# A change to a kernel

A Trainium2 kernel in Tile. Each change is traced through the code before it is run; then its result is given, and at the end why.

## The inputs

From the reference program:

~~~python
D_MODEL = 1024
BATCH = 1
SEQ = 512
DEPTH = 2
RET_HEADS = 4
RET_DK = 256
RET_DV = 512
RET_CHUNK = 128
ROPE_BASE = 10000.0
GN_EPS = 1e-5
NSA_HEADS = 16
NSA_KV_GROUPS = 2
NSA_HD = 64
CMP_LEN = 32
CMP_STRIDE = 16
CMP_HIDDEN = 256
SEL_BLOCK = 64
SEL_TOPK = 8
WINDOW = 512
NSA_Q_BLOCK = 64
FORCED_SCORE = 1e4
REL_BUCKETS = 32
REL_MAX_DIST = 128
FFN_HIDDEN = -(-8 * D_MODEL // (3 * 256)) * 256
EPS = 1e-6
NEG_INF = -1e30
SPLIT_SIZES = (RET_HEADS * RET_DK, RET_HEADS * RET_DK, RET_HEADS * RET_DV, RET_HEADS * RET_DV,
               NSA_HEADS * NSA_HD, 6 * NSA_KV_GROUPS * NSA_HD, 3 * NSA_HEADS, D_MODEL, D_MODEL)
C_IN = sum(SPLIT_SIZES)
kernel_name = "hybrid_retnet_nsa_gated_block"
_drawn_inputs = setup_inputs
def setup_inputs(seed: int = 0) -> dict:
    key = jax.random.key(seed)
    ks = jax.random.split(key, 20)
    nrm = lambda k, shape, fan: jax.random.normal(k, shape, jnp.float32) * (fan ** -0.5)
    gain = lambda k, shape: 1.0 + 0.01 * jax.random.normal(k, shape, jnp.float32)
    L = DEPTH
    return {
        "x": jax.random.normal(ks[0], (BATCH, SEQ, D_MODEL), jnp.float32),
        "norm_mix_g": gain(ks[1], (L, D_MODEL)),
        "w_in": nrm(ks[2], (L, D_MODEL, C_IN), D_MODEL),
        "cmp_pos_k": 0.02 * jax.random.normal(ks[3], (L, CMP_LEN, NSA_HD), jnp.float32),
        "cmp_pos_v": 0.02 * jax.random.normal(ks[4], (L, CMP_LEN, NSA_HD), jnp.float32),
        "cmp_w1_k": nrm(ks[5], (L, CMP_LEN * NSA_HD, CMP_HIDDEN), CMP_LEN * NSA_HD),
        "cmp_w2_k": nrm(ks[6], (L, CMP_HIDDEN, NSA_HD), CMP_HIDDEN),
        "cmp_w1_v": nrm(ks[7], (L, CMP_LEN * NSA_HD, CMP_HIDDEN), CMP_LEN * NSA_HD),
        "cmp_w2_v": nrm(ks[8], (L, CMP_HIDDEN, NSA_HD), CMP_HIDDEN),
        "w_o_ret": nrm(ks[9], (L, RET_HEADS * RET_DV, D_MODEL), RET_HEADS * RET_DV),
        "w_o_nsa": nrm(ks[10], (L, NSA_HEADS * NSA_HD, D_MODEL), NSA_HEADS * NSA_HD),
        "w_out": nrm(ks[11], (L, D_MODEL, D_MODEL), D_MODEL),
        "norm_ffn_g": gain(ks[12], (L, D_MODEL)),
        "w_ffn_in": nrm(ks[13], (L, D_MODEL, 2 * FFN_HIDDEN), D_MODEL),
        "w_ffn_out": nrm(ks[14], (L, FFN_HIDDEN, D_MODEL), FFN_HIDDEN),
        "rel_bias": 0.2 * jax.random.normal(ks[15], (REL_BUCKETS, NSA_HEADS), jnp.float32),
        "norm_final_g": gain(ks[16], (D_MODEL,)),
    }
def setup_inputs(seed=0):
    import zlib
    import numpy as np
    out = dict(_drawn_inputs(seed))
    spreads = {}
    factors = {'norm_mix_g': 5.105,
     'cmp_pos_k': 8.0,
     'cmp_pos_v': 8.0,
     'norm_ffn_g': 5.503,
     'norm_final_g': 5.71}
    for name, (base, spread) in spreads.items():
        noise = np.random.default_rng([zlib.crc32(name.encode()), seed]).standard_normal(out[name].shape)
        drawn = base * np.exp(spread * noise) if base else spread * noise
        out[name] = __import__('jax').numpy.asarray(drawn.astype(out[name].dtype))
    for name, factor in factors.items():
        out[name] = (out[name] * factor).astype(out[name].dtype)
    return out
~~~

## The kernel

This version passes the check below. Parts that the changes do not touch are left out, as marked.

~~~python
import math
from contextlib import ExitStack
import numpy as np
import concourse.bass as bass
from concourse import mybir
F32 = mybir.dt.float32
F32R = mybir.dt.float32r
AF = mybir.ActivationFunctionType
ALU = mybir.AluOpType
AX = mybir.AxisListType
P = 128
T = 512
D = 1024
NT = T // P
KD = D // P
DEPTH = 2
C_QR, C_KR, C_VR, C_GR, C_QN, C_KV, C_GATE, C_MA, C_MB = 0, 1024, 2048, 4096, 6144, 7168, 7936, 7984, 9008
HR = 4
HN = 16
NCMP = 31
FFN = 2816
HT = FFN // P
# ... lines 23 to 25 left out
class Builder:
# ... lines 27 to 31 left out
        self.sb = ep(name="sb", bufs=NSLOT)
        self.sm = ep(name="sm", bufs=6)
        self.wp = ep(name="wp", bufs=3)
        self.ps = ep(name="ps", bufs=2, space=bass.MemoryType.PSUM)
        self.turn, self.cycle = 0, CYCLE
        self.dr = ep(name="dr", bufs=1, space=bass.MemoryType.DRAM)
    def nm(self, s):
        self.uid += 1
        return f"{s}_{self.uid}"
    def u(self, s, dt=F32, w=512):
        return self.sb.tile([P, w], dt, tag="u", name=self.nm(s))
# ... lines 43 to 46 left out
    def tile(self, tag, bufs, dt=F32, w=512):
        return self.sb.tile([P, w], dt, tag=tag, name=self.nm(tag), bufs=bufs)
    def small(self, s, w, dt=F32, bufs=6):
        return self.sm.tile([P, w], dt, tag=f"s_{s}", name=self.nm(s), bufs=bufs)
    def bank(self, tag):
        return self.ps.tile([P, 512], F32, tag=tag, name=self.nm(tag), bufs=BANKS[tag])
    def mm(self):
        self.turn += 1
        return self.bank(self.cycle[self.turn % len(self.cycle)])
    def tp(self):
        return self.bank("t")
    def const(self, s, shape, dt=F32):
        return self.cst.tile(shape, dt, tag=s, name=s)
    def split(self, hi, lo, src, eng=None):
        self.nc.scalar.activation(hi, src, AF.Copy)
        (eng or self.nc.vector).tensor_sub(lo, src, hi.bitcast(F32))
# ... lines 63 to 99 stand in the diff
    def setup(self):
        nc, a = self.nc, self.a
        self.ident = self.const("ident", [P, P])
        nc.gpsimd.dma_start(self.ident, a["c_ident"])
        rows = self.u("rows", w=P)
        def load_rows():
            for l in range(DEPTH):
                nc.sync.dma_start(rows[l * 8 : l * 8 + 8], a["norm_mix_g"][l].rearrange("(k p) -> k p", p=P))
                nc.sync.dma_start(rows[16 + l * 8 : 24 + l * 8], a["norm_ffn_g"][l].rearrange("(k p) -> k p", p=P))
            nc.sync.dma_start(rows[32:40], a["norm_final_g"].rearrange("(k p) -> k p", p=P))
# ... lines 110 to 112 left out
        for hf in range(2):
            for t in range(NT):
                xt = self.u("xnat")
                nc.sync.dma_start(xt, a["x"][0, t * P : (t + 1) * P, hf * 512 : (hf + 1) * 512])
                self.xnat.append(xt)
            if hf == 0:
                load_rows()
        ps = self.tp()
        nc.tensor.transpose(ps[:, :104], rows[:104, :], self.ident[:104, :104])
        self.cols = self.const("cols", [P, 104])
# ... lines 123 to 129 stand in the diff
        nc.vector.memset(self.mhalf, -0.5)
        self.ones = self.const("ones", [P, 1])
        nc.vector.memset(self.ones, 1.0)
        self.rb = self.const("rb", [P, T])
        self.rstd = self.const("rstd", [P, NT])
        self.hrstd = self.const("hrstd", [P, NT])
        self.cosr = self.const("cosr", [P, T])
# ... lines 137 to 140 left out
        self.xs = self.dr.tile([KD, P, T], F32, tag="xs", name="xs")
        self.gs = self.dr.tile([2 * KD, P, T], F32, tag="gs", name="gs")
# ... lines 143 to 154 left out
        ps = self.mm()
# ... lines 156 to 167 left out
    def make_h(self, src, col):
        hi, lo = self.u("hh", F32R), self.u("hl", F32R)
        self.split_scaled(hi, lo, src, col)
        return hi, lo
    def acc_sq(self, acc, src):
        sq = self.u("sq")
# ... lines 174 to 178 left out
    def norm_stats(self, acc=None, ss=None):
        nc = self.nc
        if ss is None:
# ... lines 182 to 184 left out
            ss = ps[:, :NT]
# ... lines 186 to 188 left out
    def norm_bcast(self):
        nc = self.nc
        rep = self.u("rep")
        nc.vector.tensor_copy(rep.rearrange("p (t c) -> p t c", c=P),
                              self.rstd[:, :, None].broadcast_to([P, NT, P]))
        ps = self.tp()
        for t in range(NT):
            nc.tensor.matmul(ps[:, t * P : (t + 1) * P], rep[:, t * P : (t + 1) * P], self.ident, start=True, stop=True)
        nc.scalar.activation(self.rb, ps, AF.Copy)
    def start_x(self):
        nc = self.nc
        h = []
        ss = self.small("ss", 2 * NT)
        for k in range(KD):
            if k % 4 == 0:
                for t in range(NT):
                    junk = self.u("junk")
                    xn = self.xnat[k + t]
                    nc.vector.tensor_tensor_reduce(junk, xn, xn, 1.0, 0.0, ALU.mult, ALU.add, ss[:, k + t : k + t + 1])
            ps = self.mm() if k % 2 else self.tp()
            for t in range(NT):
                nc.tensor.transpose(ps[:, t * P : (t + 1) * P], self.xnat[4 * (k // 4) + t][:, (k % 4) * P : (k % 4 + 1) * P],
                                    self.ident)
            h.append(self.make_h(ps, self.gmix[0][:, k : k + 1]))
            xt = self.u("xt")
            nc.scalar.activation(xt, ps, AF.Copy)
            ST(nc).dma_start(self.xs[k], xt)
        def stats():
            s2 = self.small("s2", NT)
            nc.vector.tensor_add(s2, ss[:, :NT], ss[:, NT:])
            self.norm_stats(ss=s2)
# ... lines 220 to 241 stand in the diff
            kd, kh = self.u("kd"), self.u("kh", F32R)
            nc.vector.tensor_tensor(kd, ps, self.rb, ALU.mult)
            lo, hi = slice(0, 64), slice(64, P)
            self.split(ks[0][lo, br], ks[0][hi, br], kd[lo])
            self.split(kh[hi], ks[1][hi, br], kd[hi])
            nc.scalar.activation(ks[1][lo, br], kd[hi], AF.Copy)
        vs = [self.sb.tile([P, 4, 2, 64], F32R, tag="u", name=self.nm("vs")) for _ in range(NT)]
        gate = self.sb.tile([P, NT, HN, 3], F32, tag="gate", name=self.nm("gate"), bufs=1)
        pss = [self.bank(b) for b in "aaoo"]
        for half in range(2):
            wv = self.chunk([(lambda v: v[:, :, 0:P], view(C_KV + 384, P, half * 4, 4)),
                             (lambda v: v[:, :, P : 256 + 48], view(C_KV + 640, P + 48, half * 4, 4))], 4, 304, "k")
            for t in range(NT):
                ts = slice(t * P, (t + 1) * P)
# ... lines 256 to 260 left out
        for t in range(NT):
            src = pss[t][:, :256].rearrange("p (b d) -> p b d", d=64)
# ... lines 263 to 269 left out
    def compress(self, l, kind, ps):
# ... lines 271 to 274 left out
        for g in range(2):
            src = ps[g * 64 : g * 64 + 64].rearrange("p (t q) -> p q t", q=2)
            for q in range(2):
                nc.vector.tensor_tensor(z[q * 64 : q * 64 + 64, g], src[:, q], rbv[q * 64 : q * 64 + 64, q], ALU.mult)
        xs = []
        for r0 in range(0, 16, 7):
            rn = min(7, 16 - r0)
            xa, xh, xl = self.u("xa"), self.tile("p", NPB, F32R), self.tile("p" if kind == "k" else "pt", NPB if kind == "k" else NPT, F32R)
            xv = xa.rearrange("p (r g n) -> p r g n", g=2, n=32)
            nc.gpsimd.memset(xa, 0.0)
            for g in range(2):
                rows = z[:, g, r0 : r0 + 1]
                blocks = bass.AP(rows.tensor, rows.offset, [rows.ap[0], [1, rn], [8, NCMP]])
                nc.vector.tensor_tensor(xv[:, :rn, g, :NCMP], blocks,
                                        self.pos[kind][l][:, r0 : r0 + rn, None].broadcast_to([P, rn, NCMP]), ALU.add)
# ... lines 290 to 296 stand in the diff
                w = self.wcols(w1, r, 8, 0, 256, "k", C1[kind](nc))
# ... lines 298 to 303 stand in the diff
        nc.scalar.activation(x[rows], hid[rows, :256], AF.Copy)
        nc.scalar.activation(y[rows], hid[rows, :256], AF.Square)
        nc.vector.tensor_scalar(y[rows], y[rows], 0.044715, 1.0, ALU.mult, ALU.add)
        nc.vector.tensor_tensor(y[rows], y[rows], x[rows], ALU.mult)
        nc.scalar.activation(y[rows], y[rows], AF.Tanh, scale=GELU_C)
        nc.vector.scalar_tensor_tensor(y[rows], y[rows], 1.0, x[rows], ALU.add, ALU.mult)
        yield
        pt = self.tp()
        for c in range(2):
            nc.tensor.transpose(pt[:, c * 64 : c * 64 + 64], y[rows, c * P : (c + 1) * P], self.ident[rows, :64])
        w2 = self.a[f"cmp_w2_{kind}"][l].rearrange("(c p) d -> p c d", p=P)
        po = self.tp()
        if kind == "k":
# ... lines 317 to 324 left out
            for g in range(2):
                dst = self.kcz[g][:, 96:128]
                src = po[:, g * 32 : g * 32 + 32]
                nc.scalar.activation(dst, src, AF.Copy)
                nc.vector.tensor_sub(dst[64:128], src[64:128], dst[64:128].bitcast(F32))
        else:
# ... lines 331 to 340 left out
            for g in range(2):
                vc = self.sb.tile([P, P], F32R, tag=f"vc{g}", name=self.nm("vc"), bufs=1)
                src = po[:, g * 64 : g * 64 + 64]
                nc.scalar.activation(vc[:, :64], src, AF.Copy)
                nc.vector.tensor_sub(vc[:, 64:], src, vc[:, :64].bitcast(F32))
                self.vc.append(vc)
    def nsa_q(self, l, h, quad, qs, eng=None):
        nc, w = self.nc, self.a["w_in"][l]
# ... lines 349 to 360 stand in the diff
            for g in range(2):
                hi, lo = self.u("qh", F32R), self.u("ql", F32R)
                r, o = (slice(x * 64, x * 64 + 64) for x in (g, 1 - g))
                self.split(hi[r], lo[r], d[r])
                for x, e in ((hi, DUP[0]), (lo, DUP[1])):
                    src = x[r].bitcast(F32)
                    if e == "a":
                        nc.scalar.activation(x[o], src, AF.Copy)
                    else:
                        (nc.vector if e == "v" else nc.gpsimd).tensor_copy(x[o], src)
                qs.append((hi, lo))
            yield
    def nsa_cmp(self, quad, qs, heads, pc):
        nc = self.nc
        ps = self.mm()
# ... lines 376 to 382 left out
        pt = self.tp()
# ... lines 384 to 390 left out
        for i in range(NT):
            n = min(NCMP, 7 + 8 * i)
            x0 = 415 - P * i
# ... lines 394 to 421 left out
    def nsa_scores(self, st):
# ... lines 423 to 425 left out
        ks = self.ks[g]
# ... lines 427 to 440 left out
        for i in range(2):
            w = (i + 1) * P
            ts = slice(i * P, w)
            ps = self.bank("a")
            dst = ps[:, : 2 * w].rearrange("p (b n) -> p b n", b=2)
# ... lines 446 to 450 left out
        def normalise(br):
# ... lines 452 to 455 left out
            for i in range(NT):
                eng = nc.gpsimd if i < POOL_SCALE else nc.vector
                eng.tensor_scalar(pr[br][i], pr[br][i], r[:, i : i + 1], None, ALU.mult)
        st["norm"] = normalise
        for br in range(2):
            for i in range(2, NT):
                w = (i + 1) * P
                ts = slice(i * P, w)
# ... lines 464 to 470 left out
    def nsa_values(self, st):
        nc = self.nc
        h, pr, s = st["h"], st["p"], st["s"]
        g = h // 8
        po = st["po"] = self.bank("o")
        queue = []
        def multiply(br, j, th, tl):
            lhs = self.vs[j][:, br * 2 + g].rearrange("p a d -> p (a d)")
            nc.tensor.matmul(po[:, j * P :], lhs, th, start=br == 0 and j == 0, stop=False)
            nc.tensor.matmul(po[:, j * P :], lhs, tl, start=False, stop=False)
        for br in range(2):
            if not NORM:
                st["norm"](br)
                yield
            for j in range(NT):
                n = T - j * P
                pt = self.tp()
                for i in range(j, NT):
                    nc.tensor.transpose(pt[:, (i - j) * P : (i - j + 1) * P], pr[br][i][:, j * P : (j + 1) * P], self.ident)
                th, tl = self.tile("pt", NPT, F32R), self.tile("pt", NPT, F32R)
                self.split(th[:, :n], tl[:, :n], pt[:, :n])
                queue.append((br, j, th[:, :n], tl[:, :n]))
                if len(queue) > LAG:
                    multiply(*queue.pop(0))
                yield
        while queue:
            multiply(*queue.pop(0))
            yield
    def nsa_finish(self, st):
        nc = self.nc
        po, b, s = st["po"], st["h"] // 8, st["s"]
        rows = slice(32 * s, 32 * s + 32)
        for i, x in enumerate(st["pc"]):
            nc.tensor.matmul(po, self.vc[b][rows], x[rows], start=False, stop=i == 1)
        if b == 0:
            self.ot = self.u("ot")
        dst = self.ot[64 * b : 64 * b + 64]
        nc.scalar.activation(dst, po[64:128], AF.Copy)
        nc.vector.tensor_tensor(dst, po[0:64], dst, ALU.add)
        yield
        if b == 1:
            self.os.append(self.ot)
    def gate_steps(self, l, h):
# ... lines 514 to 520 stand in the diff
                        self.mm3(ps, [(wv[j][0][:, k], wv[j][1][:, k], h[k][0], h[k][1])], start=k == 0, stop=k == KD - 1)
                        yield
                    t = self.tile("mt", 2)
                    nc.scalar.activation(t, ps, AF.Copy)
                    nc.gpsimd.tensor_mul(t, t, self.rb)
                    nc.scalar.activation(t, t, AF.Tanh, scale=0.5)
# ... lines 527 to 537 stand in the diff
        for _ in range(n):
            if next(gen, "end") == "end":
                return
# ... lines 541 to 555 stand in the diff
                    self.spread_bias(quad)
        prep, plan = {}, [(1, 1, lambda: self.nsa_cmp(0, qs[0], heads, pcs[0]), 10)]
# ... lines 558 to 568 stand in the diff
        def load_strip(st):
            st["strip"] = self.sb.tile([P, T], F32, tag="strip", name=self.nm("strip"), bufs=NST)
            nc.sync.dma_start(st["strip"], self.bs[st["h"]][127 : 127 + 639 * P].rearrange("(p l) -> p l", l=639)[:, :T])
        for n in range(HN + 2):
            gens = []
            if n == 0 or n % 4 == 3 and n + 1 < HN:
                for m in range(4):
# ... lines 576 to 587 stand in the diff
                    self.merge(gens)
            else:
                self.merge(gens)
        for _ in fill:
            pass
        self.cycle = CYCLE
        w = self.a["w_o_nsa"][l]
        os = []
        for ot in self.os:
            os.append((self.u("oh", F32R), self.u("ol", F32R)))
            self.split(*os[-1], ot)
        for c in range(4):
            wv = self.chunk([(lambda v, g=g: v[g * 64 : g * 64 + 64], w[g * 512 : g * 512 + 512, c * 256 : c * 256 + 256]
# ... lines 601 to 606 left out
    def rotary(self, w, h):
        nc = self.nc
        p1, p2 = self.proj_t(w, 0, h), self.proj_t(w, 1, h)
        out = []
        a, b = self.u("ra"), self.u("rb")
        nc.vector.tensor_tensor(a, p1, self.cosr, ALU.mult)
        nc.vector.tensor_tensor(b, p2, self.sinr, ALU.mult)
        nc.gpsimd.tensor_sub(a, a, b)
        c, d = self.u("rc"), self.u("rd")
        nc.vector.tensor_tensor(c, p1, self.sinr, ALU.mult)
        nc.vector.tensor_tensor(d, p2, self.cosr, ALU.mult)
        nc.gpsimd.tensor_add(c, c, d)
        for x in (a, c):
            hi, lo = self.u("rh", F32R), self.u("rl", F32R)
# ... lines 621 to 634 stand in the diff
        for dst, name in ((self.cosr, "c_cos"), (self.sinr, "c_sin")):
            nc.gpsimd.tensor_mul(dst, self.ld("cs", self.a[name]), self.rb)
        y = [None] * KD
        def qk(hd, c):
            return self.rotary(self.wcols(w, 0, KD, c + hd * 256, 256), h)
        q, k = qk(0, C_QR), qk(0, C_KR)
        for hd in range(HR):
            dec = self.ld("dec", self.a["c_dec"][hd])
            s0, s1, s2 = [[self.tile("pt", NPT, F32R) for _ in range(n)] for n in (2, 2, 1)]
            st = [s0, [x[:, : 3 * P] for x in s1], [s2[0][:, : 2 * P], s2[0][:, 2 * P :]], [x[:, 3 * P :] for x in s1]]
            v, og, zs = [], [], []
            def scores():
# ... lines 647 to 655 left out
            def values():
                for t, ps in enumerate(self.proj_n(w, C_VR + hd * 512, h)):
                    hi, lo = self.tile("p", NPB, F32R), self.tile("p", NPB, F32R)
# ... lines 659 to 667 left out
            def output():
                for i in range(NT):
# ... lines 670 to 678 left out
                    nc.gpsimd.tensor_tensor(rs[:, 0:1], rs[:, 0:1], self.mhalf[:, 0:1], ALU.pow)
                    nc.vector.scalar_tensor_tensor(rs[:, 1:2], mv[:, 0:1], -1.0, rs[:, 0:1], ALU.mult, ALU.mult)
                    z = self.tile("strip", NST)
                    nc.scalar.activation(z, ps, AF.Identity, scale=rs[:, 0:1], bias=rs[:, 1:2])
                    if og:
                        nc.gpsimd.tensor_mul(og[i], z, og[i])
                    else:
                        zs.append(z)
            for part in ((values, scores, gates, output) if hd == 0 else
                         (scores, values, gates, output) if hd + 1 < HR else (scores, values, output, gates)):
                part()
            if hd + 1 < HR:
# ... lines 691 to 697 stand in the diff
                self.split(hi, lo, pt)
                ogt.append((hi, lo))
            if hd + 1 < HR:
                k = qk(hd + 1, C_KR)
            for c in range(2):
                wv = self.wcols(self.a["w_o_ret"][l], hd * 4, 4, c * 512, 512)
                for j in range(4):
                    n = c * 4 + j
                    ps = self.proj_t(wv, j, ogt)
                    if hd == 0:
                        y[n] = self.u("yr")
                        nc.scalar.activation(y[n], ps, AF.Copy)
# ... lines 710 to 715 left out
                    else:
# ... lines 717 to 719 left out
                        hi, lo = self.u("mh", F32R), self.u("ml", F32R)
# ... lines 721 to 724 left out
    def mix(self, l, m):
        nc = self.nc
        x, hn, acc = [], [], None
        for c in range(4):
            wo = self.wcols(self.a["w_out"][l], 0, KD, c * 256, 256)
            for j in range(2):
                n = 2 * c + j
                xt = self.u("xt")
                ps = self.proj_t(wo, j, m)
                nc.vector.tensor_add(xt, ps, self.ld("xo", self.xs[n]))
                hn.append(self.make_h(xt, self.gffn[l][:, n : n + 1]))
                acc = self.acc_sq(acc, xt)
                x.append(xt)
        def stats():
            self.norm_stats(acc)
# ... lines 740 to 799 stand in the diff
        for l in range(DEPTH):
# ... lines 801 to 808 stand in the diff
POOL_SCALE = 1
NPB = 11
# ... lines 811 to 829 stand in the diff
    half = 128
    freqs = (10000.0 ** (-np.arange(half, dtype=f).astype(np.float64) / half)).astype(f)
    ang = (np.arange(T, dtype=f)[:, None] * freqs).astype(np.float64)
    dist = np.arange(T)
    large = 16 + (np.log(np.maximum(dist, 1).astype(f) / f(16)) / f(math.log(8.0)) * f(16)).astype(np.int32)
    bucket = np.where(dist < 16, dist, np.minimum(large, 31))
    onehot = lambda d: (np.arange(33)[:, None] == np.where(d >= 0, bucket[np.maximum(d, 0)], 32)).astype(f)
# ... lines 837 to 872 left out
~~~

## The check

Each version is built for the chip and then run in the instruction-level simulator with its race detector on. The run must end, and the outputs must be finite and agree with the reference within bounds. A version can fail by a data race, a semaphore race, a deadlock, NaN or inf, wrong values, a read of memory that it has not written, or a refusal by the build. The simulator fills memory that was never written with NaN and refuses most reads of bytes that still belong to an earlier tile. Tile gives a tile its slot at its first write; tiles of one tag take their slots in the order in which the code first writes them, while other ready work may be reordered; a deadlock over slots is found when the kernel is built. The race detector takes semaphore waits and drains, with what follows from them, as order. Queue order serves between TensorE's matmuls and transposes, except in the row-tile case below; on another engine it does not order a compute instruction's write after an earlier compute instruction's read, whatever the distance. It also counts as data races, when nothing orders them, two engines on one PSUM bank and 32-partition quadrant, reads included; two matmuls from different row tiles of one tiling mode into one bank and quadrant; and two Pool instructions in which different Q7 cores both read or both write the same 16 partitions, the cores being counted from each operand's start partition. A wait on an engine's compute instruction covers its earlier compute instructions. Most reads of SBUF or PSUM bytes last written under another tensor's name are refused, padding included.

## Change 1, to the kernel above

~~~diff
--- before.py
+++ after.py
@@ -63,37 +63,39 @@
     def split_scaled(self, hi, lo, src, col):
         self.nc.scalar.activation(hi, src, AF.Copy, scale=col)
         self.nc.vector.scalar_tensor_tensor(lo, src, col, hi.bitcast(F32), ALU.mult, ALU.subtract)
-    def chunk(self, srcs, kt, n, by="n", eng=None, fill=False):
-        nc = self.nc
-        f, (nr, nh) = ("f", FW) if fill and FW else ("w", (WR, WH))
-        raw = self.wp.tile([P, 2048], F32, tag=f + "r", name=self.nm("wr"), bufs=nr)
+    def raw(self, srcs, kt, n):
+        raw = self.wp.tile([P, 2048], F32, tag="wr", name=self.nm("wr"), bufs=WR)
         rv = raw[:, : kt * n].rearrange("p (k n) -> p k n", k=kt)
         for dst, src in srcs:
-            self.last_load = nc.sync.dma_start(dst(rv), src)
+            self.last_load = self.nc.sync.dma_start(dst(rv), src)
+        return rv
+    def cut(self, src, eng=None):
+        hi, lo = (self.wp.tile([P, 1024], F32R, tag=t, name=self.nm(t), bufs=WH) for t in ("wh", "wl"))
+        k = src.shape[1]
+        hv, lv = (v[:, : k * src.shape[2]].rearrange("p (k n) -> p k n", k=k) for v in (hi, lo))
+        self.split(hv, lv, src, eng)
+        return hv, lv
+    def chunk(self, srcs, kt, n, by="n", eng=None):
+        rv = self.raw(srcs, kt, n)
+        if by == "n":
+            return [self.cut(rv[:, :, s : s + P], eng) for s in range(0, n, P)]
         out = []
-        step = P if by == "n" else max(1, min(kt, 1024 // n))
-        for s in range(0, n if by == "n" else kt, step):
-            hi, lo = (self.wp.tile([P, 1024], F32R, tag=t, name=self.nm(t), bufs=nh) for t in (f + "h", f + "l"))
-            src = rv[:, :, s : s + P] if by == "n" else rv[:, s : min(kt, s + step)]
-            k = src.shape[1]
-            hv, lv = (v[:, : k * src.shape[2]].rearrange("p (k n) -> p k n", k=k) for v in (hi, lo))
-            self.split(hv, lv, src, eng)
-            if by == "n":
-                out.append((hv, lv))
-            else:
-                out += [(hv[:, i], lv[:, i]) for i in range(k)]
+        step = max(1, min(kt, 1024 // n))
+        for s in range(0, kt, step):
+            hv, lv = self.cut(rv[:, s : min(kt, s + step)], eng)
+            out += [(hv[:, i], lv[:, i]) for i in range(hv.shape[1])]
         return out
-    def wcols(self, w, k0, kt, c0, n, by="n", eng=None, fill=False):
+    def wcols(self, w, k0, kt, c0, n, by="n", eng=None):
         src = w[k0 * P : (k0 + kt) * P, c0 : c0 + n].rearrange("(k p) n -> p k n", p=P)
-        return self.chunk([(lambda v: v, src)], kt, n, by, eng, fill)
+        return self.chunk([(lambda v: v, src)], kt, n, by, eng)
     def mm3(self, ps, items, start=True, stop=True):
         n = len(items)
         for i, (lh, ll, rh, rl) in enumerate(items):
             self.nc.tensor.matmul(ps, lh, rh, start=start and i == 0, stop=False)
             self.nc.tensor.matmul(ps, lh, rl, start=False, stop=False)
             self.nc.tensor.matmul(ps, ll, rh, start=False, stop=stop and i == n - 1)
-    def proj_t(self, w, j, acts, s="pj"):
-        ps = self.mm()
+    def proj_t(self, w, j, acts, bank=None):
+        ps = self.bank(bank) if bank else self.mm()
         wh, wl = w[j]
         self.mm3(ps, [(wh[:, k], wl[:, k], ah, al) for k, (ah, al) in enumerate(acts)])
         return ps
@@ -123,7 +125,6 @@
         nc.vector.tensor_copy(self.cols, ps[:, :104])
         self.gmix = [self.cols[:, l * 8 : l * 8 + 8] for l in range(DEPTH)]
         self.gffn = [self.cols[:, 16 + l * 8 : 24 + l * 8] for l in range(DEPTH)]
-        self.gfin = self.cols[:, 32:40]
         self.pos = {"k": [self.cols[:, 40 + l * 16 : 56 + l * 16] for l in range(DEPTH)],
                     "v": [self.cols[:, 72 + l * 16 : 88 + l * 16] for l in range(DEPTH)]}
         self.mhalf = self.const("mhalf", [P, NT])
@@ -220,22 +221,25 @@
             self.norm_bcast()
         self.stats = stats
         return h
-    def nsa_kv(self, l, h):
+    def nsa_kv(self, l, h, q0):
         nc, w = self.nc, self.a["w_in"][l]
         view = lambda c, n, k0=0, kt=KD: w[k0 * P : (k0 + kt) * P, c : c + n].rearrange("(k p) n -> p k n", p=P)
         wc = self.wcols(w, 0, KD, C_KV, 256)
-        psc = [self.proj_t(wc, j, h) for j in range(2)]
-        wk = self.chunk([(lambda v: v[:, :, :P], view(C_KV + 256, P)), (lambda v: v[:, :, P:], view(C_KV + 512, P))], KD, 256)
+        psc = [self.proj_t(wc, j, h, "f") for j in range(2)]
+        wk = self.raw([(lambda v: v[:, :, :P], view(C_KV + 256, P)), (lambda v: v[:, :, P:], view(C_KV + 512, P))], KD, 256)
         self.stats()
         nc.vector.tensor_scalar(self.hrstd, self.rstd, 0.5, None, ALU.mult)
-        psk = [self.proj_t(wk, 0, h)]
+        psk = [self.proj_t([self.cut(wk[:, :, :P])], 0, h, "a")]
         comp = {kind: self.compress(l, kind, psc[i]) for i, kind in enumerate("kv")}
-        for kind in "kv":
+        for kind in "kvk":
             next(comp[kind])
-        psk.append(self.proj_t(wk, 1, h))
+        psk.append(self.proj_t([self.cut(wk[:, :, P:])], 0, h, "a"))
         if l == 0:
             self.setup_bias()
-        for kind in "kv":
+        next(comp["k"])
+        for kind in "vv":
+            for _ in range(9):
+                next(q0, None)
             next(comp[kind])
         ks = [self.sb.tile([P, 2, T], F32R, tag=f"ks{g}", name=self.nm("ks"), bufs=1) for g in range(2)]
         for br, ps in enumerate(psk):
@@ -290,7 +294,7 @@
             self.split(xh, xl, xa)
             xs.append((xh, xl))
         yield
-        hid = self.bank("f")
+        hid = self.bank("o")
         w = None
         for r in range(16):
             if r % 8 == 0:
@@ -298,6 +302,8 @@
             xh, xl = xs[r // 7]
             c = slice(r % 7 * 64, r % 7 * 64 + P)
             self.mm3(hid[:, :256], [(xh[:, c], xl[:, c], w[r % 8][0], w[r % 8][1])], start=r == 0, stop=r == 15)
+            if r == 7:
+                yield
         x = self.u("gx", w=256)
         y = self.u("gy", w=256)
         rows = slice(0, 64)
@@ -349,12 +355,13 @@
         view = lambda c: w[:, c : c + P].rearrange("(k p) n -> p k n", p=P)
         t0 = 2 * quad
         v4 = lambda v: v.rearrange("p k (a b d) -> p k a b d", a=2, b=2)
-        wq = self.chunk([(lambda v, g=g, a=a: v4(v)[:, :, a, g], w[:, C_QN + g * 512 + (t0 + a) * 64 : C_QN + g * 512 + (t0 + a + 1) * 64]
-                          .rearrange("(k p) n -> p k n", p=P)) for g in range(2) for a in range(2)], KD, 256, eng=eng)
+        wq = self.raw([(lambda v, g=g, a=a: v4(v)[:, :, a, g], w[:, C_QN + g * 512 + (t0 + a) * 64 : C_QN + g * 512 + (t0 + a + 1) * 64]
+                          .rearrange("(k p) n -> p k n", p=P)) for g in range(2) for a in range(2)], KD, 256)
         for a in range(2):
-            ps = self.mm()
+            wh, wl = self.cut(wq[:, :, a * P : (a + 1) * P], eng)
+            ps = self.bank("f")
             for k in range(KD):
-                self.mm3(ps, [(wq[a][0][:, k], wq[a][1][:, k], h[k][0], h[k][1])], start=k == 0, stop=k == KD - 1)
+                self.mm3(ps, [(wh[:, k], wl[:, k], h[k][0], h[k][1])], start=k == 0, stop=k == KD - 1)
                 yield
             d = self.u("qd")
             nc.vector.scalar_tensor_tensor(d, ps, 0.125, self.rb, ALU.mult, ALU.mult)
@@ -514,7 +521,7 @@
         nc, w = self.nc, self.a["w_in"][l]
         for c in range(4):
             for kind, c0 in ((1, C_MB), (0, C_MA)):
-                wv = self.wcols(w, 0, KD, c0 + c * 256, 256, eng=nc.gpsimd, fill=True)
+                wv = self.wcols(w, 0, KD, c0 + c * 256, 256, eng=nc.gpsimd)
                 for j in range(2):
                     ps = self.bank("f")
                     for k in range(KD):
@@ -527,11 +534,11 @@
                     ST(nc).dma_start(self.gs[kind * KD + 2 * c + j], t)
     @staticmethod
     def merge(gens):
-        live = [[0, n, g] for g, n in gens]
+        live = [[0, n, a, b, g] for g, n, a, b in gens]
         while live:
-            x = min(live, key=lambda x: (x[0] + 1) / x[1])
+            x = min(live, key=lambda x: x[2] + (x[3] - x[2]) * (x[0] + 0.5) / x[1])
             x[0] += 1
-            if next(x[2], "end") == "end":
+            if next(x[4], "end") == "end":
                 live.remove(x)
     @staticmethod
     def take(gen, n):
@@ -541,15 +548,14 @@
             yield
     def nsa(self, l, h):
         nc = self.nc
-        self.ks, self.vs, self.gate = self.nsa_kv(l, h)
+        qs = [[] for _ in range(4)]
+        q0 = self.nsa_q(l, h, 0, qs[0])
+        self.ks, self.vs, self.gate = self.nsa_kv(l, h, q0)
         self.cycle = NCYCLE
         self.os = []
         heads = []
         fill = self.gate_steps(l, h)
-        qs = [[] for _ in range(4)]
         pcs = [[] for _ in range(4)]
-        for _ in self.nsa_q(l, h, 0, qs[0]):
-            pass
         if l == 0:
             with self.tc.issue_after(self.last_load.ins):
                 for quad in range(1, 4):
@@ -558,11 +564,11 @@
         for quad in range(1, 4):
             n = 4 * quad
             plan.append((n - 2, 2, lambda quad=quad: self.nsa_q(l, h, quad, qs[quad], nc.gpsimd), 18))
-            plan.append((n, 1, lambda quad=quad: self.nsa_cmp(quad, qs[quad], heads, pcs[quad]), 10))
+            plan.append((n, CSPAN, lambda quad=quad: self.nsa_cmp(quad, qs[quad], heads, pcs[quad]), 10))
         for n0, span, make, steps in plan:
             g = make()
             for i in range(span):
-                prep.setdefault(n0 + i, []).append((self.take(g, -(-steps // span)) if i < span - 1 else g, -(-steps // span)))
+                prep.setdefault(n0 + i, []).append((self.take(g, -(-steps // span)) if i < span - 1 else g, -(-steps // span), 0, 1))
         for n in range(HN):
             quad, s = n // 4, n % 4
             heads.append({"h": 2 * quad + s // 2 + 8 * (s % 2), "s": s, "pc": pcs[quad]})
@@ -576,12 +582,12 @@
                     load_strip(heads[(n + 3) // 4 * 4 + m])
             if n < HN:
                 heads[n]["q"] = qs[n // 4][n % 4]
-                gens.append((self.nsa_scores(heads[n]), 6))
+                gens.append((self.nsa_scores(heads[n]), 6, *AT["scores"]))
             if 0 < n <= HN:
-                gens.append((self.nsa_values(heads[n - 1]), (8 if NORM else 10) + LAG))
+                gens.append((self.nsa_values(heads[n - 1]), (8 if NORM else 10) + LAG, *AT["values"]))
             if n > 1:
-                gens.append((self.nsa_finish(heads[n - 2]), FIN))
-            gens.append((self.take(fill, FILL[n]), FILL[n] * BURST))
+                gens.append((self.nsa_finish(heads[n - 2]), 1, *AT["finish"]))
+            gens.append((self.take(fill, FILL[n]), FILL[n], *AT["fill"]))
             gens += prep.get(n, [])
             if n in MAN:
                 with self.tc.manual_schedule(engines={getattr(mybir.EngineType, e) for e in ME}):
@@ -621,14 +627,15 @@
             self.split(hi, lo, x)
             out.append((hi, lo))
         return out
-    def proj_n(self, w, c0, h):
+    def proj_n(self, w, c0, acts, k0=0):
         pss = [self.mm() for _ in range(NT)]
-        for half in range(2):
-            wv = self.wcols(w, half * 4, 4, c0, 512, "k")
+        n = len(acts)
+        for s in range(0, n, 4):
+            wv = self.wcols(w, k0 + s, min(4, n - s), c0, 512, "k")
             for t in range(NT):
                 ts = slice(t * P, (t + 1) * P)
-                self.mm3(pss[t], [(h[half * 4 + k][0][:, ts], h[half * 4 + k][1][:, ts], wv[k][0], wv[k][1])
-                                  for k in range(4)], start=half == 0, stop=half == 1)
+                self.mm3(pss[t], [(acts[s + k][0][:, ts], acts[s + k][1][:, ts], *wv[k]) for k in range(len(wv))],
+                         start=s == 0, stop=s + 4 >= n)
         return pss
     def retention(self, l, h):
         nc, w = self.nc, self.a["w_in"][l]
@@ -691,7 +698,7 @@
                 q = qk(hd + 1, C_QR)
             ogt = []
             for c in range(4):
-                pt = self.tp()
+                pt = self.mm()
                 for i in range(NT):
                     nc.tensor.transpose(pt[:, i * P : (i + 1) * P], og[i][:, c * P : (c + 1) * P], self.ident)
                 hi, lo = self.tile("p", NPB, F32R), self.tile("p", NPB, F32R)
@@ -740,60 +747,95 @@
             self.norm_bcast()
         self.stats = stats
         return x, hn
+    def hidden(self, l, h, k0, kt):
+        nc = self.nc
+        wi = self.a["w_ffn_in"][l]
+        hid = []
+        for c in range(kt // 2):
+            c0 = (k0 + 2 * c) * P
+            wa = self.wcols(wi, 0, KD, c0, 256)
+            wb = self.wcols(wi, 0, KD, FFN + c0, 256)
+            for j in range(2):
+                pa, pb = self.proj_t(wa, j, h), self.proj_t(wb, j, h)
+                if k0 == 0 and c == 0 and j == 0:
+                    self.stats()
+                t = self.u("fa")
+                nc.vector.tensor_tensor(t, pa, self.rb, ALU.mult)
+                nc.scalar.activation(t, t, AF.Silu)
+                nc.gpsimd.tensor_mul(t, t, self.rb)
+                nc.vector.tensor_tensor(t, pb, t, ALU.mult)
+                hi, lo = self.u("fh", F32R), self.u("fl", F32R)
+                self.split(hi, lo, t)
+                hid.append((hi, lo))
+        return hid
     def ffn(self, l, x, h):
-        nc = self.nc
-        wi, wo = self.a["w_ffn_in"][l], self.a["w_ffn_out"][l]
+        nc, wo = self.nc, self.a["w_ffn_out"][l]
         hn, acc = [], None
-        for k0, kt in ((0, 8), (8, 8), (16, 6)):
-            hid = []
-            for c in range(kt // 2):
-                c0 = (k0 + 2 * c) * P
-                wa = self.wcols(wi, 0, KD, c0, 256)
-                wb = self.wcols(wi, 0, KD, FFN + c0, 256)
-                for j in range(2):
-                    pa, pb = self.proj_t(wa, j, h), self.proj_t(wb, j, h)
-                    if k0 == 0 and c == 0 and j == 0:
-                        self.stats()
-                    t = self.u("fa")
-                    nc.vector.tensor_tensor(t, pa, self.rb, ALU.mult)
-                    nc.scalar.activation(t, t, AF.Silu)
-                    nc.gpsimd.tensor_mul(t, t, self.rb)
-                    nc.vector.tensor_tensor(t, pb, t, ALU.mult)
-                    hi, lo = self.u("fh", F32R), self.u("fl", F32R)
-                    self.split(hi, lo, t)
-                    hid.append((hi, lo))
+        for k0, kt in GROUPS:
+            hid = self.hidden(l, h, k0, kt)
             for c in range(4):
                 wv = self.wcols(wo, k0, kt, c * 256, 256)
                 for j in range(2):
                     n = 2 * c + j
                     ps = self.proj_t(wv, j, hid)
                     nc.vector.tensor_add(x[n], ps, x[n])
-                    if k0 == 16:
+                    if k0 + kt == HT:
                         acc = self.acc_sq(acc, x[n])
-                        if l + 1 < DEPTH:
-                            hn.append(self.make_h(x[n], self.gmix[l + 1][:, n : n + 1]))
-                            ST(nc).dma_start(self.xs[n], x[n])
+                        hn.append(self.make_h(x[n], self.gmix[l + 1][:, n : n + 1]))
+                        ST(nc).dma_start(self.xs[n], x[n])
         def stats():
             self.norm_stats(acc)
-            if l + 1 < DEPTH:
-                self.norm_bcast()
+            self.norm_bcast()
         self.stats = stats
         return hn
-    def final(self, x):
-        nc = self.nc
-        self.stats()
-        for n in range(KD):
-            g = self.u("xg")
-            nc.vector.tensor_scalar(g, x[n], self.gfin[:, n : n + 1], None, ALU.mult)
-            pt = self.tp()
-            for t in range(NT):
-                nc.tensor.transpose(pt[:, t * P : (t + 1) * P], g[:, t * P : (t + 1) * P], self.ident)
-            o = self.u("xo")
-            for t in range(NT):
-                ts = slice(t * P, (t + 1) * P)
-                nc.scalar.activation(o[:, ts], pt[:, ts], AF.Copy, scale=self.rstd[:, t : t + 1])
-            nc.sync.dma_start(self.out[0, :, n * P : (n + 1) * P].rearrange("(t p) d -> p t d", p=P),
-                              o.rearrange("p (t d) -> p t d", d=P))
+    def last_ffn(self, l, x, h):
+        nc, wo = self.nc, self.a["w_ffn_out"][l]
+        gf, xn = [], []
+        for hf in range(2):
+            gf.append(self.tile("p", NPB))
+            nc.sync.dma_start(gf[hf], self.a["norm_final_g"][None, hf * 512 : hf * 512 + 512].broadcast_to([P, 512]))
+        ss = self.small("ss", 2 * NT)
+        for k0, kt in GROUPS:
+            hid = self.hidden(l, h, k0, kt)
+            if k0 == 0:
+                for hf in range(2):
+                    for t in range(NT):
+                        pt = self.mm()
+                        for c in range(4):
+                            nc.tensor.transpose(pt[:, c * P : (c + 1) * P], x[hf * 4 + c][:, t * P : (t + 1) * P], self.ident)
+                        xn.append(self.tile("p", NPB))
+                        nc.scalar.activation(xn[-1], pt, AF.Copy)
+            last = k0 + kt == HT
+            for hf in range(2):
+                if last and hf == 1:
+                    wv = self.wcols(wo, k0, 4, 512, 512, "k") + self.wcols(wo, k0 + 4, kt - 4, 512, 512, "k")
+                else:
+                    pss = self.proj_n(wo, hf * 512, hid, k0)
+                for t in range(NT):
+                    xt = xn[hf * 4 + t]
+                    if last and hf == 1:
+                        ps = self.mm()
+                        ts = slice(t * P, (t + 1) * P)
+                        self.mm3(ps, [(hid[k][0][:, ts], hid[k][1][:, ts], *wv[k]) for k in range(kt)])
+                    else:
+                        ps = pss[t]
+                    nc.vector.tensor_add(xt, ps, xt)
+                    if last:
+                        sq = self.u("sq")
+                        nc.scalar.activation(sq, xt, AF.Square, accum_out=ss[:, hf * NT + t : hf * NT + t + 1])
+                        nc.vector.tensor_tensor(xt, xt, gf[hf], ALU.mult)
+                        if hf == 1:
+                            self.finish(t, ss, xn[t], xt)
+    def finish(self, t, ss, x0, x1):
+        nc = self.nc
+        r = self.small("fr", 1)
+        nc.vector.tensor_tensor(r, ss[:, t : t + 1], ss[:, NT + t : NT + t + 1], ALU.add)
+        nc.vector.tensor_scalar(r, r, 1.0 / D, 1e-6, ALU.mult, ALU.add)
+        nc.gpsimd.tensor_tensor(r, r, self.mhalf[:, 0:1], ALU.pow)
+        nc.scalar.activation(x0, x0, AF.Copy, scale=r)
+        nc.vector.tensor_scalar(x1, x1, r, None, ALU.mult)
+        for hf, x in enumerate((x0, x1)):
+            nc.sync.dma_start(self.out[0, t * P : (t + 1) * P, hf * 512 : hf * 512 + 512], x)
     def build(self):
         self.setup()
         h = self.start_x()
@@ -801,8 +843,11 @@
             self.nsa(l, h)
             m = self.retention(l, h)
             x, h2 = self.mix(l, m)
-            h = self.ffn(l, x, h2)
-        self.final(x)
+            if l + 1 < DEPTH:
+                h = self.ffn(l, x, h2)
+            else:
+                self.last_ffn(l, x, h2)
+GROUPS = ((0, 8), (8, 8), (16, 6))
 NSLOT = 42
 WR = 2
 WH = 3
@@ -811,19 +856,18 @@
 NPT = 6
 NLD = 4
 NST = 8
-BURST = 2
+AT = {"scores": (0, 1), "values": (0, 1), "finish": (0, 0), "fill": (0, 0.5)}
+CSPAN = 1
 FILL = [16, 12, 4, 4, 8, 8, 4, 4, 8, 8, 4, 4, 8, 8, 8, 8, 8, 8]
 NORM = 0
-C1 = {"k": lambda nc: nc.gpsimd, "v": lambda nc: nc.gpsimd}
+C1 = {"k": lambda nc: nc.vector, "v": lambda nc: nc.vector}
 DUP = "aa"
 MAN = []
 ME = ["PE"]
 BANKS = {"a": 2, "o": 2, "t": 2, "f": 2}
-FW = None
 CYCLE = "afo"
 NCYCLE = "f"
-LAG = 2
-FIN = 20
+LAG = 3
 ST = lambda nc: nc.scalar
 def constants():
     f = np.float32
~~~

### Trace

1. Hunks in order.
 - `chunk` becomes `raw` (tag "wr", bufs WR=2) and `cut` (tags "wh"/"wl", bufs WH=3). `fill` and `FW` go.
 - `proj_t` takes `bank`.
 - `gfin` goes.
 - `nsa_kv` puts `psc` in "f" and `psk` in "a", delays the second `wk` cut, and runs q0 inside the loop.
 - `compress` puts `hid` in "o" and yields once more, at r==7.
 - `nsa_q` cuts per `a`, bank "f".
 - `gate_steps` drops `fill=`.
 - `merge` takes four-field entries, and `nsa` supplies them.
 - `proj_n` becomes general in its K tiles.
 - The `ogt` transposes move from `tp` to `mm`.
 - `ffn` is split into `hidden`, `ffn`, `last_ffn` and `finish`.
 - `final` goes. C1 becomes vector, and LAG becomes 3.

2. `raw`/`cut` against `chunk`: by "n", 256 columns give two cuts of [P,8,128], 1024 elements each. By "k" with n=512, step is 2; with n=256 it is 4; with n=304 it is 3. The sizes fit 1024 and 2048 as before. `src` is 3-D in every caller. The arithmetic is the same.

3. Generator counts. `compress` now yields after `xs`, after r=7 and after the GELU. "kvk" takes k to yield 2 and v to yield 1. `next(comp["k"])` takes k to 3, and "vv" takes v to 2 and then 3. Both stand after the GELU, where the old two rounds left them. The tail is resumed in lines left out, in the same state as before.
 `nsa_q` yields 8+1 times per `a`, 18 in all. Two rounds of 9 `next` calls reach the 18th yield, which follows the last `qs.append`, so `qs[0]` has four entries before `nsa` uses them. `self.rb` is written by `self.stats()` before the first of these calls.

4. Do the "f" banks jam? `psc` holds both. q0's first `ps = self.bank("f")` needs `psc[0]` or `psc[1]` released. The readers of `psc[0]` are the `z` multiplies of k's first stage, emitted earlier and needing only `rb`. The second needs the other of these or q0's first bank released; `psc[1]` is read in v's first stage. At l=0, `norm_bcast` takes "t" and `norm_stats` gets `ss=s2`, so neither waits for an "f" bank. At l=1 `norm_stats(acc)` gets its `ps` from lines 182 to 184, left out. A bank from "f" there would wait for `psc`, whose readers wait for `rb`; nothing printed shows which tag it is.

5. Which bank does `setup_bias` get while `psk` holds both "a" banks? `start_x` calls `mm` for k=1,3,5,7, so turns 1 to 4 are f, o, a, f. `psc`, `psk` and `hid` no longer advance the turn. The printed `ps = self.mm()` at line 155 is then turn 5, 5 % 3 = 2, "o", if it stands in `setup_bias` and nothing unseen advances the turn. `hid` of k holds the other "o". `hid` of v needs one released: `hid` of k is read by the GELU emitted before it. `pss = aaoo` follows the `kd` reads of `psk` and the GELU reads of both `hid`. No circle shows.

6. "wr" slots in `nsa_kv`, as far as v's w1 halves: wc is 1, wk is 2, k's w1 first half 3, second half 4, q0 5, v's halves 6 and 7. Load 4 needs load 2 or load 3 free, and the last cuts of both are emitted before it. Load 7 needs load 5 or load 6 free, and q0's second cut comes in the second group of nine, before v's r==8. "wh": a w1 half takes two of three and is fully used by r=7, before the yield. This closes on the emission order.

7. LAG=3 against NPT=6. The queue holds three pairs when the fourth is split: 8 "pt" tiles for 6 slots. Does the fourth split wait for ever? It waits for the first pair, whose `multiply` is emitted after it. That multiply reads only `vs`, its own th/tl and `po`, nothing of the fourth pair, and it precedes all other multiplies into `po`. It is ready work and may go first; each later blocked split is freed alike by the next oldest pair. `po` is one of two "o" banks, and the other belongs to head n-2, whose finish is emitted first. The extra lag costs overlap and forms no cycle.

8. `merge`: finish has (0,0), key 0, so its whole body runs first in round n. Its `po` multiplies were flushed in round n-1. `pc` for a quad is made in round 4*quad (round 1 for quad 0), before that quad's first finish, at 4*quad+2 or 2. The fill takes sum to 132 against 128 yields. Each of the two finish matmuls of a head uses the same `rows`, one row tile. The later quads' `nsa_q` now holds one "wh" instead of two, beside the fill's two.

9. `proj_n`: with eight inputs s=0,4, start and stop as before. With six, s=0 takes 4 and s=4 takes 2, and 4+4>=6 stops. Rows start at k0+s, and the output is [tokens, 512 features]. Four `mm` banks over three tags of two buffers fit.

10. The `ogt` transposes use `mm`, and each `pt` is read by the following `split`; the preceding rotary's banks are read inside `rotary`.

11. `last_ffn` memory. "p" takes 2 `gf` plus 8 `xn`, 10 of 11. In "u", x 8, h 16 and hid 16 make 40, plus one `fa`, within 42; x is released after the transposes that follow the first `hidden`. The last half cuts 2+1 = 3 weight pairs, exactly WH, and all are used by the four `t` loops with no other cut between.

12. Values. `xn[hf*4+t]` takes four transposes of x[hf*4+c], columns t, giving tokens by 512 features. Each group adds its product; `hidden` calls `stats` only at k0=0. In group (16,6), 16+6=22=HT sets `last`. Square is taken before `gf` multiplies, so `ss` holds the sum of unscaled squares; columns t and 4+t are summed, times 1/1024, plus 1e-6, to the power -0.5. The output is x*g*r, as RMS norm wants. Each `ss` column is written before `finish` reads it, since hf=0 runs first.

13. Operand rules. `tensor_add(xt, ps, xt)` has one PSUM input. The Pool `pow` has SBUF operands only, on full partitions, so each core keeps its 16. `gf` loads DRAM with a repeated source, which the Trainium skill's DMA page allows. The ScalarE page gives ACTIVATE an accumulator output, used by `accum_out`; whether the builder starts it fresh is not printed. `scale=r` is a per-partition pointer as elsewhere. Tile tracks Square, the in-place multiply and the stores through the same tiles.

14. Weighing. The riskiest places are the two "f" banks held by `psc` across `self.stats()` at l=1, resting on unseen lines, and the "pt" oversubscription, closed by `multiply` not depending on the new pair. No certain failure follows from the printed lines. The forecast is a pass, with a slot deadlock as the main alternative.

Verdict before the run: it passes the check (chance of passing: 73 in 100).

### Result

The version passed the check.

## Why change 1 passed

A near version deadlocked:

~~~text
DeadlockException: Deadlock detected!
Tile fl_3921_19182 (needed by I-19184, InstTensorTensor from kernel.py::62) is waiting for a slot of tag 'u' of pool 'sb' (bufs=42); all of that tag's slots are held by fa_3919_19176, fh_3855_18708, fh_3860_18767, fh_3875_18846, fh_3880_18905, fh_3895_18984, fh_3900_19043, fh_3915_19122, fh_3920_19181, fl_3856_18709, fl_3861_18768, fl_3876_18847, fl_3881_18906, fl_3896_18985, fl_3901_19044, fl_3916_19123, gf_3711_17756, gf_3712_17758, hh_3651_17468, hh_3657_17503, hh_3668_17549, hh_3674_17585, hh_3685_17631, hh_3691_17667, hh_3702_17713, hh_3708_17749, hl_3652_17469, hl_3658_17504, hl_3669_175 [cut]
[cut]
~~~

From that version to this one (the hunks that bear on the fault; 12 others are left out):

~~~diff
--- before.py
+++ after.py
@@ -786,5 +793,5 @@
         gf, xn = [], []
         for hf in range(2):
-            gf.append(self.u("gf"))
+            gf.append(self.tile("p", NPB))
             nc.sync.dma_start(gf[hf], self.a["norm_final_g"][None, hf * 512 : hf * 512 + 512].broadcast_to([P, 512]))
         ss = self.small("ss", 2 * NT)
@@ -797,5 +804,5 @@
                         for c in range(4):
                             nc.tensor.transpose(pt[:, c * P : (c + 1) * P], x[hf * 4 + c][:, t * P : (t + 1) * P], self.ident)
-                        xn.append(self.u("xn"))
+                        xn.append(self.tile("p", NPB))
                         nc.scalar.activation(xn[-1], pt, AF.Copy)
             last = k0 + kt == HT
~~~

A tight place is tag "u" during the first `hidden` of `last_ffn`. Live there are eight `x` tiles, which are not transposed until that call returns, sixteen `hh`/`hl` of `h`, which later groups still need, and up to sixteen `fh`/`fl`. With one `fa` that makes 41 of `NSLOT = 42`. The lines that keep it so are `gf.append(self.tile("p", NPB))` and, once the transposes follow, `xn.append(self.tile("p", NPB))`: two `gf` plus eight `xn` take 10 of the 11 "p" slots.

The near version wrote `gf.append(self.u("gf"))` and `xn.append(self.u("xn"))`. Its message shows `fl_3921_19182` waiting for a "u" slot while `fa_3919_19176`, eight `fh`, seven `fl` and both `gf` hold theirs. The list is cut, but its names are those of the second `hidden`, and with `hh` and `hl` at eight each and eight `xn` it comes to 1 + 8 + 7 + 2 + 16 + 8 = 42. The last `fa` is freed only by the subtraction that writes the missing `fl`. The `xn` tiles stay live across `hidden`: the adds emitted after it, and `finish`, still use them.

The message states the rule: a tile waits for a slot of its tag. Moving `gf` alone leaves 41 at this point; no version with only one of the two moved is shown.

On a chip. No chip run of this version is shown, and a pass in the simulator leaves that open.

The trace in hindsight. Step 11 decided it: "In "u", x 8, h 16 and hid 16 make 40, plus one `fa`, within 42", with `gf` and `xn` counted in "p" at 10 of 11. The near version's message is from the second `hidden`, where eight `xn` stand in place of the eight `x`, and with the two `gf` they fill all 42 before the last `fl`. One remark in step 5 is false: it says that `hid` no longer advances the turn, but `hid = self.bank("f")` did not advance it before the change either; only `psc` and `psk` did. The turn count that it gives for line 155 does not depend on this. Recounted: 18 yields of `nsa_q`, 132 fill takes against 128, 8 "pt" tiles for 6 slots.

The pass settles for the build and simulator the doubts about the "f" banks at l=1 (step 4) and the "pt" slots under LAG=3 (step 7). Steps 3, 4, 5 and 13 rested partly on left-out lines or unprinted builder behaviour: the tail of `compress`, the bank in `norm_stats`, the place of `ps = self.mm()`, and the start of `accum_out`.

To carry over. When a change adds tiles that stay live across a helper such as `hidden`, add up every live tile of their tag at the helper's last allocation, including inputs freed only after it returns, and compare the sum with that tag's `bufs`.
